# A change to a kernel

A Trainium2 kernel in Tile. Each change is traced through the code before it is run; then its result is given, and at the end why.

## The inputs

From the reference program:

~~~python
D_MODEL = 2048
BATCH = 1
SEQ = 256
DEPTH = 1
MIX_WIDTH = D_MODEL
ATTN_WIDTH = MIX_WIDTH // 2
SSM_WIDTH = MIX_WIDTH - ATTN_WIDTH
HEAD_DIM = 64
N_Q_HEADS = ATTN_WIDTH // HEAD_DIM
KV_RATIO = 8
N_KV_HEADS = N_Q_HEADS // KV_RATIO
KV_DIM = N_KV_HEADS * HEAD_DIM
WINDOW = 128
SSM_GROUP = 16
N_SSM_GROUPS = SSM_WIDTH // SSM_GROUP
STATE = 64
IN_COLS = ATTN_WIDTH + 2 * KV_DIM + SSM_WIDTH
D_FF = ((8 * D_MODEL // 3 + 255) // 256) * 256
CONV_WIDTH = 3
EPS = 1e-6
NEG = -1e30
kernel_name = "hybrid_swa_s5_convffn_sandwich_adaln"
_drawn_inputs = setup_inputs
def setup_inputs(seed: int = 0) -> dict:
    key = jax.random.key(seed)
    ks = jax.random.split(key, 32)
    nrm = jax.random.normal
    G, P, H = N_SSM_GROUPS, STATE, SSM_GROUP
    return {
        "x": nrm(ks[0], (BATCH, SEQ, D_MODEL), jnp.float32),
        "c": nrm(ks[1], (BATCH, D_MODEL), jnp.float32),
        "w_ada": nrm(ks[2], (DEPTH, D_MODEL, 6 * D_MODEL), jnp.float32) * (0.5 * D_MODEL ** -0.5),
        "b_ada": nrm(ks[3], (DEPTH, 6 * D_MODEL), jnp.float32) * 0.02,
        "g_pre_mix": 1.0 + 0.1 * nrm(ks[4], (DEPTH, D_MODEL), jnp.float32),
        "g_post_mix": 1.0 + 0.1 * nrm(ks[5], (DEPTH, D_MODEL), jnp.float32),
        "w_in": nrm(ks[6], (DEPTH, D_MODEL, IN_COLS), jnp.float32) * D_MODEL ** -0.5,
        "attn_sinks": nrm(ks[7], (DEPTH, N_Q_HEADS), jnp.float32),
        "lam_re": -0.5 + 0.01 * nrm(ks[8], (DEPTH, G, P), jnp.float32),
        "lam_im": jnp.pi * jnp.arange(P, dtype=jnp.float32)[None, None, :]
                  + 0.01 * nrm(ks[9], (DEPTH, G, P), jnp.float32),
        "log_step": jax.random.uniform(ks[10], (DEPTH, G), jnp.float32,
                                       minval=math.log(1e-3), maxval=math.log(1e-1)),
        "ssm_b_re": nrm(ks[11], (DEPTH, G, P, H), jnp.float32) * (2 * H) ** -0.5,
        "ssm_b_im": nrm(ks[12], (DEPTH, G, P, H), jnp.float32) * (2 * H) ** -0.5,
        "ssm_c_re": nrm(ks[13], (DEPTH, G, H, P), jnp.float32) * 0.5,
        "ssm_c_im": nrm(ks[14], (DEPTH, G, H, P), jnp.float32) * 0.5,
        "ssm_d": nrm(ks[15], (DEPTH, G, H), jnp.float32),
        "w_glu": nrm(ks[16], (DEPTH, SSM_WIDTH, SSM_WIDTH), jnp.float32) * SSM_WIDTH ** -0.5,
        "g_attn_out": 1.0 + 0.1 * nrm(ks[17], (DEPTH, ATTN_WIDTH), jnp.float32),
        "g_ssm_out": 1.0 + 0.1 * nrm(ks[18], (DEPTH, SSM_WIDTH), jnp.float32),
        "w_out": nrm(ks[19], (DEPTH, MIX_WIDTH, D_MODEL), jnp.float32) * MIX_WIDTH ** -0.5,
        "g_pre_ffn": 1.0 + 0.1 * nrm(ks[20], (DEPTH, D_MODEL), jnp.float32),
        "g_post_ffn": 1.0 + 0.1 * nrm(ks[21], (DEPTH, D_MODEL), jnp.float32),
        "w_up": nrm(ks[22], (DEPTH, D_MODEL, 2 * D_FF), jnp.float32) * D_MODEL ** -0.5,
        "conv_w": nrm(ks[23], (DEPTH, CONV_WIDTH, 2 * D_FF), jnp.float32) * CONV_WIDTH ** -0.5,
        "conv_b": nrm(ks[24], (DEPTH, 2 * D_FF), jnp.float32) * 0.01,
        "w_down": nrm(ks[25], (DEPTH, D_FF, D_MODEL), jnp.float32) * D_FF ** -0.5,
    }
def setup_inputs(seed=0):
    import zlib
    import numpy as np
    out = dict(_drawn_inputs(seed))
    spreads = {}
    factors = {'attn_sinks': 3.227, 'lam_re': 8.0, 'conv_b': 7.389}
    for name, (base, spread) in spreads.items():
        noise = np.random.default_rng([zlib.crc32(name.encode()), seed]).standard_normal(out[name].shape)
        drawn = base * np.exp(spread * noise) if base else spread * noise
        out[name] = __import__('jax').numpy.asarray(drawn.astype(out[name].dtype))
    for name, factor in factors.items():
        out[name] = (out[name] * factor).astype(out[name].dtype)
    return out
~~~

## The kernel

This version passes the check below.

~~~python
import math
from contextlib import ExitStack
import concourse.bass as bass
import concourse.tile as tile
from concourse import mybir
from concourse._compat import with_exitstack
F32 = mybir.dt.float32
F32R = mybir.dt.float32r
AF = mybir.ActivationFunctionType
ALU = mybir.AluOpType
AX = mybir.AxisListType
PSUM = bass.MemoryType.PSUM
DRAM = bass.MemoryType.DRAM
P = 128
D = 2048
KD = D // P
S = 256
FF = 5632
KF = FF // P
HD = 64
T = 8
NC = S // T
NQ = 32
SH = 16
EPS = 1e-6
NEG = -1e30
MAGIC = 12582912.0
TWO_PI = 2.0 * math.pi
TP1 = 6.28125
TP2 = 0.0019350051879882812
TP3 = TWO_PI - TP1 - TP2
SH_M, SC_M, GT_M, SH_F, SC_F, GT_F = range(6)
C1 = {}
_off = 0
for _n, _w in (("cT", 16), ("ident", 128), ("bT", 96), ("g_pre_mix", 16), ("g_pre_ffn", 16), ("g_post_ffn", 16),
               ("g_attn", 8), ("g_ssm", 8), ("sinks", 16), ("lam_re", 32), ("lam_im", 32), ("log_step", 32)):
    C1[_n] = (_off, _w)
    _off += _w
C1W = _off
def dap(ap, offset, dims):
    return bass.AP(tensor=ap.tensor, offset=ap.offset + offset, ap=[list(d) for d in dims])
@with_exitstack
def decoder_layer(ctx: ExitStack, tc: tile.TileContext, i, out, dbg=None, upto=99):
    nc = tc.nc
    ctx.enter_context(tc.manual_schedule(engines={mybir.EngineType.SP}))
    V, A, G, PE = nc.vector, nc.scalar, nc.gpsimd, nc.tensor
    const = ctx.enter_context(tc.tile_pool(name="const", bufs=1, reuse_waits="tile"))
    rawp = ctx.enter_context(tc.tile_pool(name="rawp", bufs=5, reuse_waits="tile"))
    keep = ctx.enter_context(tc.tile_pool(name="keep", bufs=1, reuse_waits="tile"))
    dram = ctx.enter_context(tc.tile_pool(name="dram", bufs=1, space=DRAM))
    psum = ctx.enter_context(tc.tile_pool(name="psum", bufs=1, space=PSUM))
    def bank(b, name):
        return psum.tile([P, 512], F32, tag=f"b{b}", name=name)
    cnt = [0]
    def raw(src, cols, name, q=None):
        cnt[0] += 1
        t = rawp.tile([P, 2048], F32, tag="raw", name=f"{name}_{cnt[0]}")
        (q or nc.sync).dma_start(t[:, :cols], src)
        return t
    def show(name, ap):
        if dbg is not None and name in dbg:
            nc.sync.dma_start(dbg[name], ap)
    c1 = const.tile([P, C1W], F32, name="c1")
    nc.sync.dma_start(c1, i["consts"])
    def col(name):
        o_, w_ = C1[name]
        return c1[:, o_:o_ + w_]
    ident = col("ident")
    x1 = keep.tile([P, 2, D], F32, tag="x", name="x1")
    nc.sync.dma_start(x1, i["x"])
    stat = const.tile([P, 64], F32, name="stat")
    neg_half = const.tile([P, 2], F32, name="neg_half")
    V.memset(neg_half, -0.5)
    ones = const.tile([P, P], F32, name="ones")
    V.memset(ones, 1.0)
    e_col = const.tile([P, NQ], F32, name="e_col")
    V.memset(e_col, math.e)
    csil = const.tile([P, KD], F32, name="csil")
    A.activation(csil, col("cT"), AF.Exp, scale=-1.0)
    V.tensor_scalar_add(csil, csil, 1.0)
    V.reciprocal(csil, csil)
    V.tensor_mul(csil, csil, col("cT"))
    cbc = keep.tile([P, D], F32, tag="cbc", name="cbc")
    def bcast_rows(src_cols, dst, b0):
        for n4 in range(4):
            ps = bank(b0 + n4 % 2, "ps_bc")
            for j in range(4):
                k = 4 * n4 + j
                PE.matmul(ps[:, j * P:(j + 1) * P], lhsT=src_cols[:, k:k + 1].to_broadcast([P, P]), rhs=ident,
                          start=True, stop=True)
            A.copy(dst[:, n4 * 512:(n4 + 1) * 512], ps)
    bcast_rows(csil, cbc, 6)
    ada = const.tile([P, 6 * KD], F32, name="ada")
    def ada_granule(vec, m):
        t = raw(i["w_ada"][vec, m], 2048, f"ada{vec}")
        V.tensor_tensor_reduce(t, t, cbc, 1.0, 0.0, ALU.mult, ALU.add,
                               accum_out=ada[:, vec * KD + m:vec * KD + m + 1])
    def acol(vec, m):
        return ada[:, vec * KD + m:vec * KD + m + 1]
    bp1 = const.tile([P, 6 * KD], F32, name="bp1")
    V.tensor_scalar_add(bp1, col("bT"), 1.0)
    shift = const.tile([P, 2, KD], F32, name="shift")
    scale = const.tile([P, 2, KD], F32, name="scale")
    def scale_col(which, vec, g, m):
        V.tensor_scalar(scale[:, which, m:m + 1], acol(vec, m), bp1[:, vec * KD + m:vec * KD + m + 1],
                        col(g)[:, m:m + 1], ALU.add, ALU.mult)
    def shift_col(which, vec, m):
        V.tensor_add(shift[:, which, m:m + 1], acol(vec, m), col("bT")[:, vec * KD + m:vec * KD + m + 1])
    def rstd_of(dst, sums, width, n):
        V.tensor_scalar(dst, sums, 1.0 / n, EPS, ALU.mult, ALU.add)
        G.tensor_tensor(dst, dst, neg_half[:, :width], ALU.pow)
    def act_affine(dst, src, s_, b_, *ops):
        A.activation(dst, src, AF.Identity, scale=s_, bias=b_)
    act = ctx.enter_context(tc.tile_pool(name="act", bufs=1, reuse_waits="tile"))
    s1 = ExitStack()
    p1 = s1.enter_context(tc.tile_pool(name="p1", bufs=1, reuse_waits="tile"))
    p2 = s1.enter_context(tc.tile_pool(name="p2", bufs=1, reuse_waits="tile"))
    hT = [act.tile([P, 8, S], F32, tag=f"A{j}", name=f"hT{j}") for j in range(2)]
    xn = p1.tile([P, 2, D], F32, tag="Z0", name="xn")
    for tt in range(2):
        A.activation(xn[:, tt], x1[:, tt], AF.Square, accum_out=stat[:, tt:tt + 1])
    rstd_of(stat[:, 2:4], stat[:, 0:2], 2, D)
    for tt in range(2):
        A.activation(xn[:, tt], x1[:, tt], AF.Copy, scale=stat[:, 2 + tt:3 + tt])
    for k in range(0, KD, 2):
        ps = bank(6 + (k // 2) % 2, "ps_xt")
        for kk in range(2):
            for tt in range(2):
                PE.transpose(ps[:, kk * S + tt * P:kk * S + (tt + 1) * P], xn[:, tt, (k + kk) * P:(k + kk + 1) * P], ident)
        A.copy(hT[k // 8][:, k % 8:k % 8 + 2].rearrange("p a b -> p (a b)"), ps)
    t1 = p1.tile([P, 4096], F32, tag="Z1", name="t1")
    t1o = [0]
    def tmp1(*dims):
        n = math.prod(dims)
        t = t1[:, t1o[0]:t1o[0] + n]
        t1o[0] += n
        if len(dims) > 1:
            names = "abcd"[:len(dims)]
            t = t.rearrange(f"p ({' '.join(names)}) -> p {' '.join(names)}", **dict(zip(names, dims)))
        return t
    b_in = tmp1(2, NQ, SH)
    G.dma_start(b_in, i["ssm_b"])
    b_re, b_im = b_in[:, 0], b_in[:, 1]
    lr, li = col("lam_re"), col("lam_im")
    dt, mag, ang, nn, rr, ab, sn, cs = (tmp1(NQ) for _ in range(8))
    G.tensor_tensor(dt, e_col, col("log_step"), ALU.pow)
    V.tensor_mul(mag, lr, dt)
    G.tensor_tensor(mag, e_col, mag, ALU.pow)
    V.tensor_mul(ang, li, dt)
    V.tensor_scalar(nn, ang, 1.0 / TWO_PI, MAGIC, ALU.mult, ALU.add)
    V.tensor_scalar_add(nn, nn, -MAGIC)
    V.scalar_tensor_tensor(rr, nn, -TP1, ang, ALU.mult, ALU.add)
    V.scalar_tensor_tensor(rr, nn, -TP2, rr, ALU.mult, ALU.add)
    V.scalar_tensor_tensor(rr, nn, -TP3, rr, ALU.mult, ALU.add)
    V.tensor_scalar(rr, rr, 3.1415925, -3.1415925, ALU.min, ALU.max)
    V.scalar_tensor_tensor(ab, rr, -1.0, rr, ALU.mult, ALU.max)
    half_pi = const.tile([P, 1], F32, name="half_pi")
    V.memset(half_pi, math.pi / 2)
    A.activation(sn, rr, AF.Sin)
    A.activation(cs, ab, AF.Sin, scale=-1.0, bias=half_pi)
    pw = [const.tile([P, NQ, T + 1], F32, name=f"pw{r}") for r in range(3)]
    V.memset(pw[0][:, :, 0:1], 1.0)
    V.memset(pw[1][:, :, 0:1], 0.0)
    V.tensor_mul(pw[0][:, :, 1], mag, cs)
    V.tensor_mul(pw[1][:, :, 1], mag, sn)
    ptmp = tmp1(NQ, 4)
    for n in (1, 2, 4):
        t = ptmp[:, :, :n]
        sr = pw[0][:, :, n:n + 1].to_broadcast([P, NQ, n])
        si = pw[1][:, :, n:n + 1].to_broadcast([P, NQ, n])
        zr, zi = (pw[r][:, :, 1:n + 1] for r in range(2))
        orr, oi = (pw[r][:, :, n + 1:2 * n + 1] for r in range(2))
        V.tensor_mul(orr, zr, sr)
        V.tensor_mul(t, zi, si)
        V.tensor_sub(orr, orr, t)
        V.tensor_mul(oi, zr, si)
        V.tensor_mul(t, zi, sr)
        V.tensor_add(oi, oi, t)
    V.tensor_scalar_mul(pw[2], pw[1], -1.0)
    rv = [tmp1(NQ, T) for r in range(2)]
    for j in range(T):
        for r in range(2):
            G.tensor_copy(rv[r][:, :, j], pw[r][:, :, T - j])
    den, t0, am1, fr, fi = (tmp1(NQ) for _ in range(5))
    a_re, a_im = pw[0][:, :, 1], pw[1][:, :, 1]
    V.tensor_mul(den, lr, lr)
    V.tensor_mul(t0, li, li)
    V.tensor_add(den, den, t0)
    V.reciprocal(den, den)
    V.tensor_scalar_add(am1, a_re, -1.0)
    V.tensor_mul(fr, am1, lr)
    V.tensor_mul(t0, a_im, li)
    V.tensor_add(fr, fr, t0)
    V.tensor_mul(fr, fr, den)
    V.tensor_mul(fi, a_im, lr)
    V.tensor_mul(t0, am1, li)
    V.tensor_sub(fi, fi, t0)
    V.tensor_mul(fi, fi, den)
    bb = p1.tile([P, 2, NQ, SH], F32, name="bb")
    btmp = tmp1(NQ, SH)
    frb = fr.unsqueeze(2).to_broadcast([P, NQ, SH])
    fib = fi.unsqueeze(2).to_broadcast([P, NQ, SH])
    V.tensor_mul(bb[:, 0], b_re, frb)
    V.tensor_mul(btmp, b_im, fib)
    V.tensor_sub(bb[:, 0], bb[:, 0], btmp)
    V.tensor_mul(bb[:, 1], b_im, frb)
    V.tensor_mul(btmp, b_re, fib)
    V.tensor_add(bb[:, 1], bb[:, 1], btmp)
    QN = 4
    def cmul(dst, p_re, p_im, m_re, m_im, op, tmp):
        V.tensor_mul(dst, p_re, m_re)
        V.tensor_mul(tmp, p_im, m_im)
        V.tensor_tensor(dst, dst, tmp, op)
    def bp(t):
        return t.unsqueeze(3).to_broadcast([P, QN, T, SH])
    def bm(t):
        return t.unsqueeze(2).to_broadcast([P, QN, T, SH])
    W = p1.tile([P, NQ, 2, P], F32, tag="WM", name="W")
    tmp = tmp1(QN, T, SH)
    def w_chunk(qc):
        qs = slice(qc * QN, (qc + 1) * QN)
        wt = act.tile([P, 2, QN, T, SH], F32, tag=f"B{qc % 2}", name=f"wt{qc}")
        rr_, ri_ = rv[0][:, qs], rv[1][:, qs]
        br_, bi_ = bb[:, 0, qs], bb[:, 1, qs]
        cmul(wt[:, 0], bp(rr_), bp(ri_), bm(br_), bm(bi_), ALU.subtract, tmp)
        cmul(wt[:, 1], bp(rr_), bp(ri_), bm(bi_), bm(br_), ALU.add, tmp)
        for q2 in range(QN // 2):
            ps = bank(7, "ps_wt")
            for qq in range(2):
                for r in range(2):
                    PE.transpose(ps[:, (qq * 2 + r) * P:(qq * 2 + r + 1) * P],
                                 wt[:, r, q2 * 2 + qq].rearrange("p a b -> p (a b)"), ident)
            q = qc * QN + q2 * 2
            A.copy(W[:, q:q + 2].rearrange("p a b c -> p (a b c)"), ps)
    czd = p2.tile([P, 2048], F32, tag="X", name="czd")
    c_in = czd[:, 0:1024].rearrange("p (a b c) -> p a b c", a=2, b=NQ)
    ztmp = czd[:, 1152:1664].rearrange("p (a b c) -> p a b c", a=QN, b=T)
    G.dma_start(c_in, i["ssm_c"])
    Z = []
    def z_chunk(qc):
        if qc == 0:
            Z.extend(p1.tile([P, NQ, T, SH], F32, tag=f"Z{r}", name=f"Z{r}") for r in range(2))
        qs = slice(qc * QN, (qc + 1) * QN)
        pr, pi, pn = (pw[r][:, qs, :T] for r in range(3))
        cr_, ci_ = c_in[:, 0, qs], c_in[:, 1, qs]
        cmul(Z[0][:, qs], bp(pr), bp(pi), bm(cr_), bm(ci_), ALU.subtract, ztmp)
        cmul(Z[1][:, qs], bp(pn), bp(pr), bm(cr_), bm(ci_), ALU.subtract, ztmp)
    W_AT = (2, 3, 4, 6, 7, 8, 9, 10)
    Z_AT = (11, 12, 14, 15)
    accA = [bank(b, f"accA{b}") for b in range(7)]
    for k in range(KD):
        ada_granule(SC_M, k)
        ada_granule(SH_M, k)
        wt = raw(i["w_in_a"][k], 1792, "win")
        scale_col(0, SC_M, "g_pre_mix", k)
        shift_col(0, SH_M, k)
        hk = hT[k // 8][:, k % 8]
        A.activation(hk, hk, AF.Identity, scale=scale[:, 0, k:k + 1], bias=shift[:, 0, k:k + 1])
        for ct in range(14):
            PE.matmul(accA[ct // 2][:, (ct % 2) * S:(ct % 2 + 1) * S], lhsT=wt[:, ct * P:(ct + 1) * P], rhs=hk,
                      start=(k == 0 and ct % 2 == 0), stop=(k == KD - 1), skip_group_check=True)
        if k in W_AT:
            w_chunk(W_AT.index(k))
        if k in Z_AT:
            z_chunk(Z_AT.index(k))
    wb, rw = {}, {}
    def ld_winb(k4):
        wb[k4] = raw(i["w_in_b"][k4], 2048, "winb")
    def ld_row(n):
        rw[n] = raw(i["w_row"][n], 2048, "wrow")
    accB = []
    def mm_winb(k4):
        if k4 == 0:
            accB.extend(bank(b, f"accB{b}") for b in range(2))
        wt = wb.pop(k4)
        for kk in range(4):
            k = 4 * k4 + kk
            for ct in range(4):
                PE.matmul(accB[ct // 2][:, (ct % 2) * S:(ct % 2 + 1) * S], lhsT=wt[:, kk * 512 + ct * P:kk * 512 + (ct + 1) * P],
                          rhs=hT[k // 8][:, k % 8], start=(k == 0 and ct % 2 == 0), stop=(k == KD - 1), skip_group_check=True)
    cpad = p2.tile([P, KD, 32], F32, name="cpad")
    G.memset(cpad, 0.0)
    G.tensor_copy(cpad[:, :, 0], csil)
    g1r = const.tile([P, 512], F32, name="g1r")
    rowps = []
    def mm_row(k):
        if k == 0:
            rowps.append(bank(4, "rowps"))
        t = rw.pop(k)
        for j in range(4):
            PE.matmul(rowps[0][32 * j:32 * j + 32, :], lhsT=cpad[:, k], rhs=t[:, j * 512:(j + 1) * 512], start=(k == 0),
                      stop=(k == KD - 1), tile_position=(0, 32 * j), skip_group_check=True)
        if k == KD - 1:
            bg = raw(i["bg_row"], 1024, "bg")
            V.scalar_tensor_tensor(g1r, rowps[0], 1.0, bg[:, :512], ALU.add, ALU.add)
            V.tensor_mul(g1r, g1r, bg[:, 512:1024])
    ld_winb(0)
    ld_winb(1)
    uT = act.tile([P, 8, T, NC], F32, tag="B0", name="uT")
    ud = dram.tile([8, T, SH, 8, NC], F32, name="ud")
    U = act.tile([P, 64, NC], F32, tag="B1", name="U")
    for b in range(4):
        (A.copy if b % 2 == 0 else V.tensor_copy)(
            uT[:, 2 * b:2 * b + 2], accA[b].rearrange("p (m c j) -> p m j c", m=2, j=T))
        for m in (2 * b, 2 * b + 1):
            nc.sync.dma_start(ud[m].rearrange("j h g c -> (h g) j c"), uT[:, m])
    kT = p2.tile([P, S], F32, name="kT")
    vT = p2.tile([P, S], F32, name="vT")
    A.copy(kT, accA[4][:, :S])
    A.copy(vT, accA[4][:, S:])
    mm_winb(0)
    vtok = p2.tile([P, 2, P], F32, name="vtok")
    ps = bank(4, "ps_vt")
    for tt in range(2):
        PE.transpose(ps[:, tt * P:(tt + 1) * P], vT[:, tt * P:(tt + 1) * P], ident)
    A.copy(vtok.rearrange("p a b -> p (a b)"), ps[:, :2 * P])
    ld_winb(2)
    for b in range(4):
        nc.sync.dma_start(U[:, 16 * b:16 * b + 16].rearrange("p (m g) c -> p m (g c)", m=2),
                          ud[2 * b:2 * b + 2].rearrange("m j h g c -> (j h) m (g c)"))
    ld_winb(3)
    for qc in range(len(Z_AT), 8):
        z_chunk(qc)
    mm_winb(1)
    ld_row(0)
    ld_row(1)
    Vs = p2.tile([P, NQ, 2, NC], F32, tag="V", name="Vs")
    for vb in range(4):
        ps = bank((7, 2, 3, 7)[vb], "ps_v")
        for q8 in range(8):
            q = vb * 8 + q8
            for r in range(2):
                o_ = (q8 * 2 + r) * NC
                for g2 in range(2):
                    PE.matmul(ps[g2 * HD:(g2 + 1) * HD, o_:o_ + NC], lhsT=W[:, q, r, g2 * HD:(g2 + 1) * HD],
                              rhs=U[:, 2 * q + g2], start=True, stop=True, tile_position=(0, HD * g2),
                              skip_group_check=True)
        A.copy(Vs[:, vb * 8:vb * 8 + 8].rearrange("p q r c -> p (q r c)"), ps)
    X = p2.tile([P, NQ, 2, NC], F32, tag="X", name="X")
    V.memset(X[:, :, :, 0:1], 0.0)
    V.tensor_copy(X[:, :, :, 1], Vs[:, :, :, 0])
    a8 = p2.tile([P, 2, NQ, 2], F32, name="a8")
    for r in range(2):
        G.tensor_copy(a8[:, 0, :, r], pw[0][:, :, T])
        G.tensor_copy(a8[:, 1, :, r], pw[2 - r][:, :, T])
    st1 = p2.tile([P, NQ, 2], F32, name="st1")
    st2 = p2.tile([P, NQ, 2], F32, name="st2")
    def scan(c0, c1):
        for c in range(c0, c1):
            V.tensor_mul(st1, X[:, :, :, c], a8[:, 0])
            V.tensor_mul(st2, X[:, :, ::-1, c], a8[:, 1])
            V.tensor_add(st1, st1, Vs[:, :, :, c])
            V.tensor_add(X[:, :, :, c + 1], st1, st2)
    t2 = p1.tile([P, 8192], F32, tag="WM", name="t2")
    bd = t2[:, 0:2048].rearrange("p (a b c) -> p a b c", a=2, b=NQ)
    kd = t2[:, 4096:5120].rearrange("p (a b) -> p a b", a=T)
    dd = t2[:, 5120:5248].rearrange("p (a b) -> p a b", a=T)
    G.dma_start(dd, i["d_diag"])
    G.memset(bd, 0.0)
    for g2 in range(2):
        A.copy(bd[g2 * HD:(g2 + 1) * HD, :, :, g2 * SH:(g2 + 1) * SH], bb[g2 * HD:(g2 + 1) * HD])
    def k_half(half):
        ps = bank((2, 3)[half], "ps_k")
        for q8 in range(4):
            for r in range(2):
                for q4 in range(4):
                    q = (half * 4 + q8) * 4 + q4
                    PE.matmul(ps[q4 * 32:(q4 + 1) * 32, q8 * P:(q8 + 1) * P], lhsT=bd[:, r, q],
                              rhs=Z[r][:, q].rearrange("p a b -> p (a b)"), start=(r == 0), stop=(r == 1),
                              tile_position=(0, 32 * q4), skip_group_check=True)
        hs = slice(half * 4, half * 4 + 4)
        A.copy(kd[:, hs].rearrange("p a b -> p (a b)"), ps)
        V.tensor_add(kd[:, hs, :SH], kd[:, hs, :SH], dd[:, hs])
    scan(1, 6)
    k_half(0)
    k_half(1)
    scan(6, 12)
    kdd = dram.tile([T, P, P], F32, name="kdd")
    nc.sync.dma_start(kdd.rearrange("a p b -> p a b"), kd)
    mm_winb(2)
    ld_row(2)
    ld_row(3)
    mm_row(0)
    M = p1.tile([P, 64, P], F32, tag="WM", name="M")
    G.memset(M[:, :32], 0.0)
    G.memset(M[:, 32:], 0.0)
    for ii in range(T):
        nc.sync.dma_start(M[ii * SH:(ii + 1) * SH, :, ii * SH:],
                          dap(kdd, 0, [[P, SH], [SH * P, 64], [1, P - ii * SH]]))
    mm_winb(3)
    scan(12, NC - 1)
    for n in range(4, 10):
        ld_row(n)
        mm_row(n - 3)
    qT = act.tile([P, 8, S], F32, tag="A0", name="qT")
    for b, src in enumerate((accA[5], accA[6], accB[0], accB[1])):
        (V.tensor_copy if b % 2 else A.copy)(qT[:, 2 * b:2 * b + 2].rearrange("p a b -> p (a b)"), src)
    X2 = [p2.tile([P, NQ // 2, 2, 2, NC], F32, tag="V", name="X2a"), act.tile([P, NQ // 2, 2, 2, NC], F32, tag="B0", name="X2b")]
    for half in range(2):
        G.memset(X2[half], 0.0)
        for g2 in range(2):
            rows = slice(g2 * HD, (g2 + 1) * HD)
            A.copy(X2[half][rows, :, :, g2], X[rows, half * 16:half * 16 + 16])
    zy = p2.tile([P, 2, T, 8, SH], F32, tag="X", name="zy")
    for yb in range(4):
        ps = bank((7, 3)[yb % 2], "ps_y")
        for n4 in range(4):
            n = yb * 4 + n4
            cs_ = slice(n4 * P, (n4 + 1) * P)
            for g4 in range(4):
                PE.matmul(ps[32 * g4:32 * g4 + 32, cs_], lhsT=U[:, 4 * n + g4], rhs=M[:, 4 * n + g4], start=True, stop=False,
                          tile_position=(0, 32 * g4), skip_group_check=True)
            for r in range(2):
                for q2 in range(2):
                    q = 2 * n + q2
                    PE.matmul(ps[HD * q2:HD * q2 + HD, cs_], lhsT=X2[q // 16][:, q % 16, r].rearrange("p a b -> p (a b)"),
                              rhs=Z[r][:, q].rearrange("p a b -> p (a b)"), start=False, stop=(r == 1),
                              tile_position=(0, HD * q2), skip_group_check=True)
        n8 = (yb % 2) * 4
        A.activation(zy[:, yb // 2, :, n8:n8 + 4].rearrange("p j n h -> p n j h"),
                     ps.rearrange("p (n j h) -> p n j h", n=4, j=T), AF.Gelu_apprx_tanh)
        ld_row(10 + yb)
        mm_row(7 + yb)
    zT = act.tile([P, 2, 4, NC, T], F32, tag="B1", name="zT")
    def z_part(n):
        ps = bank((7, 3)[n % 2], "ps_z")
        for jj in range(4):
            PE.transpose(ps[:, jj * P:(jj + 1) * P], zy[:, n // 2, (n % 2) * 4 + jj].rearrange("p a b -> p (a b)"), ident)
        for jj in range(4):
            (A.copy if jj % 2 else V.tensor_copy)(
                zT[:, n // 2, :, :, (n % 2) * 4 + jj], ps[:, jj * P:(jj + 1) * P].rearrange("p (a b) -> p a b", a=4))
    mask = p2.tile([P, 3 * P], F32, name="mask")
    G.dma_start(mask, i["mask"])
    ast = p2.tile([P, 16, 6], F32, name="ast")
    prob = {}
    pso = {}
    def att_scores(n):
        hp, h2 = n // 2, n % 2
        hd = hp + 8 * h2
        rows = slice(h2 * HD, (h2 + 1) * HD)
        pss = bank(h2, "ps_s")
        PE.matmul(pss[:, :P], lhsT=qT[rows, hp, :P], rhs=kT[rows, :P], start=True, stop=True)
        PE.matmul(pss[:, P:3 * P], lhsT=qT[rows, hp, P:], rhs=kT[rows, :], start=True, stop=True)
        s_ = p2.tile([P, 3 * P], F32, tag="s", name="s_", bufs=4)
        V.scalar_tensor_tensor(s_, pss[:, :3 * P], HD ** -0.5, mask, ALU.mult, ALU.add)
        st = ast[:, hd]
        sink = col("sinks")[:, hd:hd + 1]
        V.reduce_max(st[:, 0:1], s_[:, :P], axis=AX.X)
        V.reduce_max(st[:, 1:2], s_[:, P:], axis=AX.X)
        V.tensor_scalar(st[:, 0:2], st[:, 0:2], sink, -1.0, ALU.max, ALU.mult)
        A.activation(s_[:, :P], s_[:, :P], AF.Exp, bias=st[:, 0:1], accum_out=st[:, 2:3])
        A.activation(s_[:, P:], s_[:, P:], AF.Exp, bias=st[:, 1:2], accum_out=st[:, 3:4])
        A.activation(st[:, 4:6], st[:, 0:2], AF.Exp, bias=sink)
        V.tensor_add(st[:, 2:4], st[:, 2:4], st[:, 4:6])
        V.reciprocal(st[:, 2:4], st[:, 2:4])
        V.tensor_scalar_mul(s_[:, :P], s_[:, :P], st[:, 2:3])
        V.tensor_scalar_mul(s_[:, P:], s_[:, P:], st[:, 3:4])
        prob[n] = s_
    def att_values(n):
        hp, h2 = n // 2, n % 2
        rows = slice(h2 * HD, (h2 + 1) * HD)
        s_ = prob.pop(n)
        psp = bank((2, 5)[h2], "ps_p")
        for b in range(3):
            PE.transpose(psp[:, b * P:(b + 1) * P], s_[:, b * P:(b + 1) * P], ident)
        pT = p2.tile([P, 3 * P], F32, tag="pT", name="pT", bufs=2)
        A.copy(pT, psp[:, :3 * P])
        if h2 == 0:
            pso[hp] = bank(6, "ps_o")
        cp = dict(tile_position=(0, h2 * HD), skip_group_check=True)
        o = pso[hp]
        PE.matmul(o[rows, :P], lhsT=vtok[:, 0, rows], rhs=pT[:, :P], start=True, stop=True, **cp)
        PE.matmul(o[rows, P:S], lhsT=vtok[:, 0, rows], rhs=pT[:, P:2 * P], start=True, stop=False, **cp)
        PE.matmul(o[rows, P:S], lhsT=vtok[:, 1, rows], rhs=pT[:, 2 * P:], start=False, stop=True, **cp)
        if h2 == 1:
            A.copy(qT[:, hp], pso.pop(hp)[:, :S])
    LAG = 2
    for n in range(16 + LAG):
        if n < 2:
            ld_row(14 + n)
        if n < 16:
            att_scores(n)
        if n < 5:
            mm_row(11 + n)
        if 1 <= n < 5:
            z_part(n - 1)
        if n >= LAG:
            att_values(n - LAG)
        if n >= 4 and n % 2 == 0:
            ada_granule(SC_F, n // 2 - 2)
    att = qT
    def split(hi, lo, src):
        A.copy(hi, src)
        V.tensor_sub(lo, src, hi.bitcast(F32))
    def rms_rows(pools, ps, name):
        ms, r0, t = (p_.tile([P, S], F32, tag=tag, bufs=bufs, name=f"rms_{name}") for p_, tag, bufs in pools)
        V.tensor_scalar(ms, ps, 1.0 / 1024, EPS, ALU.mult, ALU.add)
        A.activation(r0, ms, AF.Sqrt)
        V.reciprocal(r0, r0)
        V.tensor_mul(t, r0, r0)
        V.tensor_mul(t, t, ms)
        V.tensor_scalar(t, t, -0.5, 1.5, ALU.mult, ALU.add)
        V.tensor_mul(r0, r0, t)
        return r0
    psq = bank(4, "psq_a")
    for m in range(8):
        sq = p2.tile([P, S], F32, tag="pT", name="sqa", bufs=2)
        A.activation(sq, att[:, m], AF.Square)
        PE.matmul(psq[:, :S], lhsT=ones, rhs=sq, start=(m == 0), stop=(m == 7))
    r_att = rms_rows(((p2, "s", 4), (p2, "kT", 1), (p2, "s", 4)), psq[:, :S], "att")
    mh = [None, None]
    ml = [None, None]
    mh[0] = act.tile([P, 8, S], F32R, tag="A1", name="mh0")
    ml[0] = act.tile([P, 8, S], F32R, tag="B0", name="ml0")
    for m in range(8):
        V.scalar_tensor_tensor(att[:, m], att[:, m], col("g_attn")[:, m:m + 1], r_att, ALU.mult, ALU.mult)
        if m % 4 == 3:
            sl = slice(m - 3, m + 1)
            split(mh[0][:, sl], ml[0][:, sl], att[:, sl])
    s1.close()
    s2 = ExitStack()
    hilo = [s2.enter_context(tc.tile_pool(name="hilo", bufs=4, reuse_waits="tile"))]
    def hl(src, name, cols=1024):
        h = hilo[0].tile([P, 1024], F32R, tag="hi", name=f"h_{name}")
        l = hilo[0].tile([P, 1024], F32R, tag="lo", name=f"l_{name}")
        split(h[:, :cols], l[:, :cols], src)
        return h, l
    p3 = s2.enter_context(tc.tile_pool(name="p3", bufs=1, reuse_waits="tile"))
    zh = p3.tile([P, 8, S], F32R, name="zh")
    zl = p3.tile([P, 8, S], F32R, name="zl")
    zf = zT.rearrange("p n m c j -> p (n m) (c j)")
    for m in range(0, 8, 2):
        split(zh[:, m:m + 2], zl[:, m:m + 2], zf[:, m:m + 2])
    ssm = p3.tile([P, 8, S], F32, name="ssm")
    psq = bank(7, "psq_s")
    for c2 in range(4):
        wg = raw(i["w_glu"][c2], 2048, "wglu")
        for cc in range(2):
            ct = 2 * c2 + cc
            wh, wl = hl(wg[:, cc * 1024:(cc + 1) * 1024], "glu")
            ps = bank(ct % 4, "ps_g")
            n = 0
            for k in range(8):
                for l_, r_ in ((wh, zh), (wh, zl), (wl, zh)):
                    PE.matmul(ps[:, :S], lhsT=l_[:, k * P:(k + 1) * P], rhs=r_[:, k], start=(n == 0), stop=(n == 23))
                    n += 1
            sg = p3.tile([P, S], F32, tag="sg", name="sg", bufs=2)
            A.activation(sg, ps[:, :S], AF.Sigmoid)
            V.tensor_mul(ssm[:, ct], sg, zf[:, ct])
            sq = p3.tile([P, S], F32, tag="sq", name="sqs", bufs=2)
            A.activation(sq, ssm[:, ct], AF.Square)
            PE.matmul(psq[:, :S], lhsT=ones, rhs=sq, start=(ct == 0), stop=(ct == 7), skip_group_check=True)
    G1 = p3.tile([P, D], F32, name="G1")
    for j in range(4):
        ps = bank(4 + j % 2, "ps_g1")
        PE.matmul(ps, lhsT=ident[:, 32 * j:32 * j + 1].to_broadcast([P, P]), rhs=g1r, start=True, stop=True)
        A.copy(G1[:, j * 512:(j + 1) * 512], ps)
    r_ssm = rms_rows(((p3, "rms0", 1), (p3, "rms1", 1), (p3, "rms2", 1)), psq[:, :S], "ssm")
    mh[1] = act.tile([P, 8, S], F32R, tag="A0", name="mh1")
    ml[1] = act.tile([P, 8, S], F32R, tag="B1", name="ml1")
    for m in range(8):
        V.scalar_tensor_tensor(ssm[:, m], ssm[:, m], col("g_ssm")[:, m:m + 1], r_ssm, ALU.mult, ALU.mult)
        if m % 2:
            split(mh[1][:, m - 1:m + 1], ml[1][:, m - 1:m + 1], ssm[:, m - 1:m + 1])
    show("mh0", mh[0].bitcast(F32))
    show("mh1", mh[1].bitcast(F32))
    def proj_tokens(acc, kk, nk, hi, lo, wh, wl, half, tts=(0, 1)):
        for tt in tts:
            tk = slice(tt * P, (tt + 1) * P)
            for a_, b_, first, last in ((hi, wh, True, False), (hi, wl, False, False), (lo, wh, False, True)):
                for n2 in range(2):
                    PE.matmul(acc[tt * 4 + half * 2 + n2], lhsT=a_[:, tk], rhs=b_[:, n2 * 512:(n2 + 1) * 512],
                              start=(kk == 0 and first), stop=(kk == nk - 1 and last))
    TAIL = 2
    acc = [bank(b, f"mix{b}") for b in range(8)]
    held = []
    for k in range(KD):
        wo = raw(i["w_out"][k], 2048, "wout")
        for half in range(2):
            wh, wl = hl(wo[:, half * 1024:(half + 1) * 1024], "wout")
            args = (acc, k, KD, mh[k // 8][:, k % 8], ml[k // 8][:, k % 8], wh, wl, half)
            if k < KD - TAIL:
                proj_tokens(*args)
            else:
                held.append(args)
        ada_granule(SH_F, k)
        if k < 9:
            ada_granule(SC_F, 7 + k)
        shift_col(1, SH_F, k)
    for k in range(KD):
        scale_col(1, SC_F, "g_pre_ffn", k)
    for tt in range(2):
        for args in held:
            proj_tokens(*args, tts=(tt,))
    def finish_rows(pool, tt, acc, Gr, dst, o):
        cnt[0] += 1
        prod = rawp.tile([P, D], F32, tag="raw", name=f"prod_{cnt[0]}")
        for n in range(4):
            sl = slice(n * 512, (n + 1) * 512)
            junk = pool.tile([P, 512], F32, tag="junk", name="junk", bufs=1)
            A.activation(junk, acc[tt * 4 + n], AF.Square, accum_out=stat[:, o + n:o + n + 1])
            V.tensor_mul(prod[:, sl], acc[tt * 4 + n], Gr[:, sl])
        V.reduce_sum(stat[:, o + 4:o + 5], stat[:, o:o + 4], axis=AX.X)
        rstd_of(stat[:, o + 5:o + 6], stat[:, o + 4:o + 5], 1, D)
        for n in range(4):
            sl = slice(n * 512, (n + 1) * 512)
            V.scalar_tensor_tensor(dst[:, tt, sl], prod[:, sl], stat[:, o + 5:o + 6], x1[:, tt, sl], ALU.mult, ALU.add)
    hx = [(0, "A1"), (1, "A0")], [(0, "B0"), (1, "B1")]
    h2h = [act.tile([P, 8, S], F32R, tag=t, name=f"h2h{t}") for t in ("A1", "A0")]
    h2l = [act.tile([P, 8, S], F32R, tag=t, name=f"h2l{t}") for t in ("B0", "B1")]
    for tt in range(2):
        finish_rows(p3, tt, acc, G1, x1, 8 + 16 * tt)
        o = 16 + 16 * tt
        for n in range(4):
            junk = p3.tile([P, 512], F32, tag="junk", name="junk", bufs=1)
            A.activation(junk, x1[:, tt, n * 512:(n + 1) * 512], AF.Square, accum_out=stat[:, o + n:o + n + 1])
        V.reduce_sum(stat[:, o + 4:o + 5], stat[:, o:o + 4], axis=AX.X)
        rstd_of(stat[:, o + 5:o + 6], stat[:, o + 4:o + 5], 1, D)
        diag = p3.tile([P, P], F32, tag="diag", name="diag", bufs=2)
        V.tensor_scalar_mul(diag, ident, stat[:, o + 5:o + 6])
        for k4 in range(4):
            ps = bank(tt * 4 + k4, "ps_x2")
            for kk in range(4):
                k = k4 * 4 + kk
                PE.matmul(ps[:, kk * P:(kk + 1) * P], lhsT=x1[:, tt, k * P:(k + 1) * P], rhs=diag, start=True, stop=True)
            hf = p3.tile([P, 4, P], F32, tag="hf", name="hf", bufs=2)
            for kk in range(4):
                k = k4 * 4 + kk
                (V.tensor_scalar if kk % 2 else act_affine)(hf[:, kk], ps[:, kk * P:(kk + 1) * P], scale[:, 1, k:k + 1],
                                                            shift[:, 1, k:k + 1], ALU.mult, ALU.add)
            ks = slice((k4 * 4) % 8, (k4 * 4) % 8 + 4)
            tk = slice(tt * P, (tt + 1) * P)
            split(h2h[k4 // 2][:, ks, tk], h2l[k4 // 2][:, ks, tk], hf)
    show("x1", x1)
    show("h2", h2h[0].bitcast(F32))
    s2.close()
    if upto <= 3:
        return
    hilo[0] = ctx.enter_context(tc.tile_pool(name="hilo2", bufs=4, reuse_waits="tile"))
    p4 = ctx.enter_context(tc.tile_pool(name="p4", bufs=1, reuse_waits="tile"))
    ffa = p4.tile([P, KF, S], F32, name="ffa")
    cw = p4.tile([P, 2, KF, 4], F32, name="cw")
    G.dma_start(cw, i["conv"])
    def up_tile(f, vg):
        wu = raw(i["w_up"][f, vg], 2048, "wup")
        ps = bank((2 * f + vg) % 6, "ps_u")
        n = 0
        for half in range(2):
            wh, wl = hl(wu[:, half * 1024:(half + 1) * 1024], "wup")
            for k in range(8):
                for l_, r_ in ((wh, h2h), (wh, h2l), (wl, h2h)):
                    PE.matmul(ps[:, :S], lhsT=l_[:, k * P:(k + 1) * P], rhs=r_[half][:, k], start=(n == 0), stop=(n == 47))
                    n += 1
        w_ = cw[:, vg, f]
        y = p4.tile([P, S], F32, tag=f"y{vg}", name=f"y{vg}", bufs=2)
        A.activation(y, ps[:, :S], AF.Identity, scale=w_[:, 2:3], bias=w_[:, 3:4])
        V.scalar_tensor_tensor(y[:, 1:], ps[:, :S - 1], w_[:, 1:2], y[:, 1:], ALU.mult, ALU.add)
        V.scalar_tensor_tensor(y[:, 2:], ps[:, :S - 2], w_[:, 0:1], y[:, 2:], ALU.mult, ALU.add)
        return y
    for f in range(KF):
        yv = up_tile(f, 0)
        yg = up_tile(f, 1)
        A.activation(yg, yg, AF.Gelu_apprx_tanh)
        V.tensor_mul(ffa[:, f], yg, yv)
        if 4 <= f < 4 + KD:
            ada_granule(GT_F, f - 4)
    show("ffa", ffa)
    if upto <= 4:
        return
    g2c = p4.tile([P, KD], F32, name="g2c")
    V.tensor_add(g2c, ada[:, GT_F * KD:], bp1[:, GT_F * KD:])
    V.tensor_mul(g2c, g2c, col("g_post_ffn"))
    G2 = p4.tile([P, D], F32, name="G2")
    bcast_rows(g2c, G2, 6)
    acc = [bank(b, f"dn{b}") for b in range(8)]
    held = []
    for f in range(KF):
        wd = raw(i["w_down"][f], 2048, "wdn")
        fh = p4.tile([P, S], F32R, tag="fh", name="fh", bufs=3)
        fl = p4.tile([P, S], F32R, tag="fl", name="fl", bufs=3)
        split(fh, fl, ffa[:, f])
        for half in range(2):
            wh, wl = hl(wd[:, half * 1024:(half + 1) * 1024], "wdn")
            args = (acc, f, KF, fh, fl, wh, wl, half)
            if f < KF - TAIL:
                proj_tokens(*args)
            else:
                held.append(args)
    for tt in range(2):
        for args in held:
            proj_tokens(*args, tts=(tt,))
        finish_rows(p4, tt, acc, G2, x1, 48 + 8 * tt)
        nc.sync.dma_start(out[tt * P:(tt + 1) * P], x1[:, tt])
def _layout(x, c, w_ada, b_ada, g_pre_mix, g_post_mix, w_in, attn_sinks, lam_re, lam_im, log_step, ssm_b_re, ssm_b_im,
            ssm_c_re, ssm_c_im, ssm_d, w_glu, g_attn_out, g_ssm_out, w_out, g_pre_ffn, g_post_ffn, w_up, conv_w, conv_b,
            w_down):
    import numpy as np
    a = {}
    f32 = np.float32
    def cols(v):
        return v.reshape(-1, P).T
    def state(v):
        return v.reshape(NQ, 2, HD).transpose(1, 2, 0).reshape(P, NQ)
    pair = np.concatenate([np.concatenate([np.arange(HD) + h * HD for h in (m, m + 8)]) for m in range(8)])
    feat = np.arange(1024).reshape(8, 8, SH).transpose(0, 2, 1).reshape(-1)
    zfeat = (np.arange(2)[:, None, None, None] * 32 + np.arange(4)[None, :, None, None]
             + np.arange(8)[None, None, :, None] * 4) * SH + np.arange(SH)
    zfeat = zfeat.reshape(-1)
    parts = {
        "cT": cols(c[0]), "ident": np.eye(P, dtype=f32), "bT": cols(b_ada[0]), "g_pre_mix": cols(g_pre_mix[0]),
        "g_pre_ffn": cols(g_pre_ffn[0]), "g_post_ffn": cols(g_post_ffn[0]), "g_attn": cols(g_attn_out[0][pair]),
        "g_ssm": cols(g_ssm_out[0][zfeat]), "sinks": np.broadcast_to(attn_sinks[0][None], (P, 16)),
        "lam_re": state(lam_re[0]), "lam_im": state(lam_im[0]),
        "log_step": state(np.broadcast_to(log_step[0][:, None], (64, HD))),
    }
    a["consts"] = np.concatenate([parts[n] for n in C1], axis=1)
    a["x"] = x[0].reshape(2, P, D).transpose(1, 0, 2)
    a["w_ada"] = w_ada[0].T.reshape(6, KD, P, D)
    w = w_in[0]
    wq, wk, wv, wu = w[:, :1024][:, pair], w[:, 1024:1152], w[:, 1152:1280], w[:, 1280:]
    wu = wu[:, feat]
    a["w_in_a"] = np.concatenate([wu, wk, wv, wq[:, :512]], axis=1).reshape(KD, P, 1792)
    def state4(v):
        return v.reshape(NQ, 2, HD, SH).transpose(1, 2, 0, 3).reshape(P, 1, NQ, SH)
    a["ssm_b"] = np.concatenate([state4(v) for v in (ssm_b_re[0], ssm_b_im[0])], axis=1)
    a["ssm_c"] = np.concatenate([state4(v.transpose(0, 2, 1)) for v in (ssm_c_re[0], ssm_c_im[0])], axis=1)
    d = np.zeros((64, SH, SH), f32)
    d[:, np.arange(SH), np.arange(SH)] = ssm_d[0]
    a["d_diag"] = d.reshape(T, P, SH).transpose(1, 0, 2)
    a["w_in_b"] = wq[:, 512:].reshape(4, 4, P, 512).transpose(0, 2, 1, 3).reshape(4, P, 2048)
    qi, kj = np.arange(P)[:, None], np.arange(P)[None, :]
    own, prev = np.where(kj <= qi, 0.0, NEG), np.where(kj > qi, 0.0, NEG)
    a["mask"] = np.concatenate([own, prev, own], axis=1).astype(f32)
    a["w_row"] = w_ada[0][:, GT_M * D:(GT_M + 1) * D].reshape(KD, P, D)
    bg = np.zeros((P, 2, 512), f32)
    bg[::32, 0] = b_ada[0][2 * D:3 * D].reshape(4, 512)
    bg[::32, 1] = g_post_mix[0].reshape(4, 512)
    a["bg_row"] = bg.reshape(P, 1024)
    wg = w_glu[0][zfeat][:, zfeat]
    a["w_glu"] = wg.reshape(8, P, 4, 2, P).transpose(2, 1, 3, 0, 4).reshape(4, P, 2048)
    rows = np.concatenate([pair, 1024 + zfeat])
    a["w_out"] = w_out[0][rows].reshape(KD, P, D)
    a["w_up"] = w_up[0].reshape(KD, P, 2, KF, P).transpose(3, 2, 1, 0, 4).reshape(KF, 2, P, 2048)
    cv = np.concatenate([conv_w[0], conv_b], axis=0)
    a["conv"] = cv.reshape(4, 2, KF, P).transpose(3, 1, 2, 0)
    a["w_down"] = w_down[0].reshape(KF, P, D)
    return {k: np.ascontiguousarray(v) for k, v in a.items()}
def kernel(**inputs):
    import concourse.bacc as bacc
    import numpy as np
    from concourse.bass_utils import run_bass_kernel_spmd
    nc = bacc.Bacc("TRN2", target_bir_lowering=False, num_devices=1)
    arrays, args = {}, {}
    for name, a in _layout(**{k: np.asarray(v) for k, v in inputs.items()}).items():
        arrays[f"in_{name}_dram"] = a
        args[name] = nc.dram_tensor(f"in_{name}_dram", a.shape, mybir.dt.from_np(a.dtype), kind="ExternalInput").ap()
    out = nc.dram_tensor("out_0_dram", (S, D), F32, kind="ExternalOutput").ap()
    with tile.TileContext(nc, schedule_with_timeline_sim=True) as tc:
        decoder_layer(tc, args, out)
    r = run_bass_kernel_spmd(nc, [arrays], core_ids=[0])
    return r.results[0]["out_0_dram"].reshape(1, S, D)
~~~

## The check

Each version is built for the chip and then run in the instruction-level simulator with its race detector on. The run must end, and the outputs must be finite and agree with the reference within bounds. A version can fail by a data race, a semaphore race, a deadlock, NaN or inf, wrong values, a read of memory that it has not written, or a refusal by the build. The simulator fills memory that was never written with NaN and refuses most reads of bytes that still belong to an earlier tile. Tile gives a tile its slot at its first write; tiles of one tag take their slots in the order in which the code first writes them, while other ready work may be reordered; a deadlock over slots is found when the kernel is built.

## Change 1, to the kernel above

~~~diff
--- before.py
+++ after.py
@@ -196,7 +196,7 @@
     V.tensor_mul(t0, am1, li)
     V.tensor_sub(fi, fi, t0)
     V.tensor_mul(fi, fi, den)
-    bb = p1.tile([P, 2, NQ, SH], F32, name="bb")
+    bb = p1.tile([P, 2, NQ, SH], F32, tag="bb", name="bb")
     btmp = tmp1(NQ, SH)
     frb = fr.unsqueeze(2).to_broadcast([P, NQ, SH])
     fib = fi.unsqueeze(2).to_broadcast([P, NQ, SH])
@@ -249,13 +249,14 @@
     Z_AT = (11, 12, 14, 15)
     accA = [bank(b, f"accA{b}") for b in range(7)]
     for k in range(KD):
-        ada_granule(SC_M, k)
-        ada_granule(SH_M, k)
-        wt = raw(i["w_in_a"][k], 1792, "win")
-        scale_col(0, SC_M, "g_pre_mix", k)
-        shift_col(0, SH_M, k)
         hk = hT[k // 8][:, k % 8]
-        A.activation(hk, hk, AF.Identity, scale=scale[:, 0, k:k + 1], bias=shift[:, 0, k:k + 1])
+        with tc.high_priority():
+            ada_granule(SC_M, k)
+            ada_granule(SH_M, k)
+            wt = raw(i["w_in_a"][k], 1792, "win")
+            scale_col(0, SC_M, "g_pre_mix", k)
+            shift_col(0, SH_M, k)
+            A.activation(hk, hk, AF.Identity, scale=scale[:, 0, k:k + 1], bias=shift[:, 0, k:k + 1])
         for ct in range(14):
             PE.matmul(accA[ct // 2][:, (ct % 2) * S:(ct % 2 + 1) * S], lhsT=wt[:, ct * P:(ct + 1) * P], rhs=hk,
                       start=(k == 0 and ct % 2 == 0), stop=(k == KD - 1), skip_group_check=True)
@@ -267,7 +268,7 @@
     def ld_winb(k4):
         wb[k4] = raw(i["w_in_b"][k4], 2048, "winb")
     def ld_row(n):
-        rw[n] = raw(i["w_row"][n], 2048, "wrow")
+        rw[n] = raw(i["w_row"][n // KD, n % KD], 2048, "wrow")
     accB = []
     def mm_winb(k4):
         if k4 == 0:
@@ -283,14 +284,24 @@
     G.tensor_copy(cpad[:, :, 0], csil)
     g1r = const.tile([P, 512], F32, name="g1r")
     rowps = []
-    def mm_row(k):
+    def mm_row(n):
+        k = n % KD
         if k == 0:
             rowps.append(bank(4, "rowps"))
-        t = rw.pop(k)
+        t = rw.pop(n)
+        ps = rowps[-1]
         for j in range(4):
-            PE.matmul(rowps[0][32 * j:32 * j + 32, :], lhsT=cpad[:, k], rhs=t[:, j * 512:(j + 1) * 512], start=(k == 0),
+            PE.matmul(ps[32 * j:32 * j + 32, :], lhsT=cpad[:, k], rhs=t[:, j * 512:(j + 1) * 512], start=(k == 0),
                       stop=(k == KD - 1), tile_position=(0, 32 * j), skip_group_check=True)
-        if k == KD - 1:
+        if n == 2 * KD - 1:
+            s2r = rawp.tile([P, 2048], F32, tag="raw", name="s2r")
+            A.copy(s2r[:, :512], ps)
+            pc = bank(4, "ps_s2")
+            for j in range(4):
+                PE.matmul(pc[:, j * 4:j * 4 + 4], lhsT=s2r[:, j * P:(j + 1) * P], rhs=ident[:, 0:P:32], start=True, stop=True)
+            V.tensor_copy(ada[:, SC_F * KD:(SC_F + 1) * KD].rearrange("p (a b) -> p b a", a=4),
+                          pc[:, :KD].rearrange("p (b a) -> p b a", b=4))
+        elif k == KD - 1:
             bg = raw(i["bg_row"], 1024, "bg")
             V.scalar_tensor_tensor(g1r, rowps[0], 1.0, bg[:, :512], ALU.add, ALU.add)
             V.tensor_mul(g1r, g1r, bg[:, 512:1024])
@@ -304,26 +315,19 @@
             uT[:, 2 * b:2 * b + 2], accA[b].rearrange("p (m c j) -> p m j c", m=2, j=T))
         for m in (2 * b, 2 * b + 1):
             nc.sync.dma_start(ud[m].rearrange("j h g c -> (h g) j c"), uT[:, m])
+    for b in range(4):
+        nc.sync.dma_start(U[:, 16 * b:16 * b + 16].rearrange("p (m g) c -> p m (g c)", m=2),
+                          ud[2 * b:2 * b + 2].rearrange("m j h g c -> (j h) m (g c)"))
+    ld_winb(2)
+    ld_winb(3)
+    for n in range(3):
+        ld_row(n)
     kT = p2.tile([P, S], F32, name="kT")
     vT = p2.tile([P, S], F32, name="vT")
     A.copy(kT, accA[4][:, :S])
     A.copy(vT, accA[4][:, S:])
-    mm_winb(0)
-    vtok = p2.tile([P, 2, P], F32, name="vtok")
-    ps = bank(4, "ps_vt")
-    for tt in range(2):
-        PE.transpose(ps[:, tt * P:(tt + 1) * P], vT[:, tt * P:(tt + 1) * P], ident)
-    A.copy(vtok.rearrange("p a b -> p (a b)"), ps[:, :2 * P])
-    ld_winb(2)
-    for b in range(4):
-        nc.sync.dma_start(U[:, 16 * b:16 * b + 16].rearrange("p (m g) c -> p m (g c)", m=2),
-                          ud[2 * b:2 * b + 2].rearrange("m j h g c -> (j h) m (g c)"))
-    ld_winb(3)
     for qc in range(len(Z_AT), 8):
         z_chunk(qc)
-    mm_winb(1)
-    ld_row(0)
-    ld_row(1)
     Vs = p2.tile([P, NQ, 2, NC], F32, tag="V", name="Vs")
     for vb in range(4):
         ps = bank((7, 2, 3, 7)[vb], "ps_v")
@@ -351,14 +355,13 @@
             V.tensor_mul(st2, X[:, :, ::-1, c], a8[:, 1])
             V.tensor_add(st1, st1, Vs[:, :, :, c])
             V.tensor_add(X[:, :, :, c + 1], st1, st2)
-    t2 = p1.tile([P, 8192], F32, tag="WM", name="t2")
-    bd = t2[:, 0:2048].rearrange("p (a b c) -> p a b c", a=2, b=NQ)
-    kd = t2[:, 4096:5120].rearrange("p (a b) -> p a b", a=T)
-    dd = t2[:, 5120:5248].rearrange("p (a b) -> p a b", a=T)
+    bd = act.tile([P, 2, NQ, 2 * SH], F32, tag="B0", name="bd")
+    dd = p2.tile([P, T, SH], F32, name="dd")
     G.dma_start(dd, i["d_diag"])
     G.memset(bd, 0.0)
     for g2 in range(2):
         A.copy(bd[g2 * HD:(g2 + 1) * HD, :, :, g2 * SH:(g2 + 1) * SH], bb[g2 * HD:(g2 + 1) * HD])
+    kd = p1.tile([P, T, P], F32, tag="bb", name="kd")
     def k_half(half):
         ps = bank((2, 3)[half], "ps_k")
         for q8 in range(4):
@@ -371,27 +374,31 @@
         hs = slice(half * 4, half * 4 + 4)
         A.copy(kd[:, hs].rearrange("p a b -> p (a b)"), ps)
         V.tensor_add(kd[:, hs, :SH], kd[:, hs, :SH], dd[:, hs])
-    scan(1, 6)
+    M = p1.tile([P, 64, P], F32, tag="WM", name="M")
+    for n in range(4):
+        G.memset(M[:, n * 16:n * 16 + 16], 0.0)
+    scan(1, NC - 1)
+    mm_winb(0)
+    mm_winb(1)
     k_half(0)
     k_half(1)
-    scan(6, 12)
     kdd = dram.tile([T, P, P], F32, name="kdd")
     nc.sync.dma_start(kdd.rearrange("a p b -> p a b"), kd)
+    vtok = p2.tile([P, 2, P], F32, name="vtok")
+    ps = bank(4, "ps_vt")
+    for tt in range(2):
+        PE.transpose(ps[:, tt * P:(tt + 1) * P], vT[:, tt * P:(tt + 1) * P], ident)
+    A.copy(vtok.rearrange("p a b -> p (a b)"), ps[:, :2 * P])
     mm_winb(2)
-    ld_row(2)
-    ld_row(3)
-    mm_row(0)
-    M = p1.tile([P, 64, P], F32, tag="WM", name="M")
-    G.memset(M[:, :32], 0.0)
-    G.memset(M[:, 32:], 0.0)
+    mm_winb(3)
+    for n in range(3, 6):
+        ld_row(n)
     for ii in range(T):
         nc.sync.dma_start(M[ii * SH:(ii + 1) * SH, :, ii * SH:],
                           dap(kdd, 0, [[P, SH], [SH * P, 64], [1, P - ii * SH]]))
-    mm_winb(3)
-    scan(12, NC - 1)
-    for n in range(4, 10):
+    for n in range(6, 9):
         ld_row(n)
-        mm_row(n - 3)
+        mm_row(n - 6)
     qT = act.tile([P, 8, S], F32, tag="A0", name="qT")
     for b, src in enumerate((accA[5], accA[6], accB[0], accB[1])):
         (V.tensor_copy if b % 2 else A.copy)(qT[:, 2 * b:2 * b + 2].rearrange("p a b -> p (a b)"), src)
@@ -419,8 +426,6 @@
         n8 = (yb % 2) * 4
         A.activation(zy[:, yb // 2, :, n8:n8 + 4].rearrange("p j n h -> p n j h"),
                      ps.rearrange("p (n j h) -> p n j h", n=4, j=T), AF.Gelu_apprx_tanh)
-        ld_row(10 + yb)
-        mm_row(7 + yb)
     zT = act.tile([P, 2, 4, NC, T], F32, tag="B1", name="zT")
     def z_part(n):
         ps = bank((7, 3)[n % 2], "ps_z")
@@ -476,18 +481,17 @@
             A.copy(qT[:, hp], pso.pop(hp)[:, :S])
     LAG = 2
     for n in range(16 + LAG):
-        if n < 2:
-            ld_row(14 + n)
         if n < 16:
             att_scores(n)
-        if n < 5:
-            mm_row(11 + n)
-        if 1 <= n < 5:
-            z_part(n - 1)
         if n >= LAG:
             att_values(n - LAG)
-        if n >= 4 and n % 2 == 0:
-            ada_granule(SC_F, n // 2 - 2)
+        if n in (8, 9, 10, 11):
+            z_part(n - 8)
+        for m in (2 * n, 2 * n + 1):
+            if m + 9 < 32:
+                ld_row(m + 9)
+            if m + 3 < 32:
+                mm_row(m + 3)
     att = qT
     def split(hi, lo, src):
         A.copy(hi, src)
@@ -584,8 +588,6 @@
             else:
                 held.append(args)
         ada_granule(SH_F, k)
-        if k < 9:
-            ada_granule(SC_F, 7 + k)
         shift_col(1, SH_F, k)
     for k in range(KD):
         scale_col(1, SC_F, "g_pre_ffn", k)
@@ -731,7 +733,7 @@
     qi, kj = np.arange(P)[:, None], np.arange(P)[None, :]
     own, prev = np.where(kj <= qi, 0.0, NEG), np.where(kj > qi, 0.0, NEG)
     a["mask"] = np.concatenate([own, prev, own], axis=1).astype(f32)
-    a["w_row"] = w_ada[0][:, GT_M * D:(GT_M + 1) * D].reshape(KD, P, D)
+    a["w_row"] = w_ada[0].reshape(KD, P, 6, D).transpose(2, 0, 1, 3)[[GT_M, SC_F]]
     bg = np.zeros((P, 2, 512), f32)
     bg[::32, 0] = b_ada[0][2 * D:3 * D].reshape(4, 512)
     bg[::32, 1] = g_post_mix[0].reshape(4, 512)
~~~

### Trace

1. Hunks in order.
- `bb` gets `tag="bb"` in p1 (bufs=1), 4 KiB per partition.
- k loop: the ada granules, the `win` load, the scale and shift columns and the `hk` affine move under `tc.high_priority()`; tag `raw`.
- `ld_row` indexes `w_row[n // KD, n % KD]`.
- `mm_row(n)`: bank 4 is reopened at n=16; at n=31 come `s2r` (tag `raw`), `ps_s2` (bank 4) and a write of the SC_F columns of `ada`.
- U loads, `ld_winb(2)`, `ld_winb(3)` and `ld_row(0..2)` move up; `mm_winb(0)`, `mm_winb(1)` and `vtok` move down.
- `t2` goes; `bd` goes to act tag B0, `dd` is a new p2 tile, `kd` takes tag `bb`.
- `M` memsets (tag WM) come earlier; `scan` runs in one piece; `ld_row(3..8)`, `mm_row(0..2)`.
- y loop loses its row loads and row matmuls.
- Attention loop: `z_part` at n=8..11, `ld_row(m+9)`, `mm_row(m+3)`.
- SC_F granules are removed; the `w_row` layout becomes [2, KD, P, D].

2. Slots of tag `raw`. The pool is `rawp = ... tc.tile_pool(name="rawp", bufs=5, ...)`, so five slots. A tile takes its slot at the DMA in `raw` and gives it back after its last reader. First writes follow code order. After the k loop that order is winb0, winb1, winb2, winb3, row0, row1, row2, row3, row4, row5, row6, row7, row8, row9, and so on.
Readers: winb k4 is read only by `mm_winb(k4)`; row n only by `mm_row(n)`.

3. First stretch. Is it a cycle that seven loads (winb0..3, row0..2) are written before `mm_winb(0)`? winb0..3 and row0 take five slots once the k-loop tiles go. row1 waits for one winb release, row2 for a second. `mm_winb(0)` needs winb0, `hT`, and banks 0 and 1, which the `uT` copies of `accA[0]` and `accA[1]` free. The ps_v matmuls ahead of it on PE need `U`. The U DMAs now stand before `ld_winb(2)` on `nc.sync`, so no blocked row load precedes them. `kdd` is issued on SP after `ld_row(2)`; that load needs `mm_winb(1)`, which stands before `k_half(0)` and does not need `kdd`. This stretch resolves: row1 and row2 take the slots of winb0 and winb1.

4. Second stretch. `mm_winb(2)` and `mm_winb(3)` free two slots; live tiles are row0, row1, row2. Then `for n in range(3, 6): ld_row(n)`. row3 and row4 fill the pool: row0..row4 hold all five slots. row5 needs a release, and the only possible one is `mm_row(0)`, which the code writes later, in `for n in range(6, 9): ld_row(n); mm_row(n - 6)`.
`mm_row(0)` needs `cpad`, row0 and bank 4 (`rowps`, after `ps_vt`, freed by the `vtok` copy). None of these depends on row5, row6 or the M DMAs. If PE may take `mm_row(0)` as ready work, row0 is released, row5 loads, and the M DMAs behind it on SP proceed. On PE nothing before `mm_row(0)` reads `M`; the ps_y matmuls come after `mm_row(2)`. So by data dependence `mm_row(0)` frees row5, `mm_row(1)` frees row6, `mm_row(2)` frees row7.

5. Third stretch. Does row8 get a slot? After `mm_row(0..2)` the live tiles are row3..row7. `ld_row(8)` needs `mm_row(3)`, written in the attention loop at n=0 (m=0) after `att_scores(0)`. Before it in code on PE stand the y loop matmuls, which need `M`; the M DMAs precede `ld_row(6)` on SP, so the stalled row8 does not hold them. `mask` arrives by `G.dma_start`, not SP. `mm_row(3)` runs, and row8 loads. In general the code writes `ld_row(m+9)` before `mm_row(m+3)`, which counts seven tiles in code order, but row j needs only `mm_row(j-5)`, and `mm_row(j-5)` needs row j-5, already resident. With SP kept in code order by `manual_schedule(engines={SP})`, each load merely stalls. Nothing else on SP is needed by PE in this loop.

6. Middle trips. At m=12 (n=6) `ld_row(21)` is written, then `mm_row(15)`, which contains `bg = raw(i["bg_row"], 1024, "bg")`. The tag order is therefore row16, ..., row21, bg, row22. Count the slots: after `mm_row(15)` releases row15, row16..row20 hold the five slots. row21 needs the release of row16, that is `mm_row(16)`.
`mm_row(16)` has k=0 and opens `rowps.append(bank(4, "rowps"))`. The psum pool has bufs=1, so tag b4 has one slot, held by `rowps[0]`. Its last reader is `V.scalar_tensor_tensor(g1r, rowps[0], 1.0, bg[:, :512], ...)`, which needs `bg`. `bg` must be first written after row21, since tiles of one tag are first written in code order, and it also stands behind row21 on the SP queue.
The cycle: row21 waits for a `raw` slot; slots are held by row16..row20; their readers `mm_row(16..20)` write the second `rowps`, which waits for bank 4; bank 4 waits for the `g1r` op; that op waits for `bg`; `bg` waits for row21. Even without the ordering, `bg` would find no free slot once row16..row20 are resident. No reordering of other work breaks this, because no other reader of those five tiles exists. This is a deadlock over slots, which the build finds.

7. Contrast of counts. In the earlier version the rows ended at 15; the second bank-4 group is what closes the loop here.

8. Remaining places.
- Tag `bb`: `kd` is first written in `k_half`, after the `bb` readers (`w_chunk`, the `bd` copies); both are 4096 bytes. No cycle, since `bd` is complete before the ps_k matmuls.
- Tag B0: uT, bd, X2b in order; `bd` waits for the `ud` stores, X2b for the ps_k matmuls. Size 2·32·32·4 = 8 KiB, equal to the slot.
- Tag WM: `M` waits for `W`'s readers, the ps_v matmuls.
- Space grows only by `dd`, 512 bytes.
- Layout: `transpose(2, 0, 1, 3)[[GT_M, SC_F]]` gives [2, KD, P, D]; index 0 equals the old slice.
- n=31: `rowps` partition 32a, column c holds feature 512a+c. `pc[p, 4j+a] = s2r[32a, 128j+p]`, feature 512a+128j+p, column m=4a+j. The copy maps `pc` (b a) to `ada` (a b), column 4a+b, which matches `acol(SC_F, m)`. All 128 partitions of `ps` are written by the four column tiles.
- `z_part` at n=8..11 uses banks 7 and 3, tag B1 after `U`'s last read in the y loop.

9. Weighing. The values and the new tags check out, and the stalls of steps 3 to 5 resolve by dependence. If the builder were stricter about those, the result would also be a slot deadlock. The cycle of step 6 among row21, `bg`, bank 4 and `mm_row(16)` holds on every schedule and is met at build time, before any simulated race or value check. The forecast is a deadlock.

Verdict before the run: it deadlocks (chance of passing: 3 in 100).

### Result

The version deadlocked.

~~~text
DeadlockException: Deadlock detected!
Tile wrow_74_1751 (needed by I-1752, InstDMACopy from kernel.py::58) is waiting for a slot of tag 'raw' of pool 'rawp' (bufs=5); all of that tag's slots are held by wrow_69_1646, wrow_70_1677, wrow_71_1683, wrow_72_1714, wrow_73_1720.
Tile rowps_1763 (needed by I-1764, InstMatmult from kernel.py::294) is waiting for a slot of tag 'b4' of pool 'psum' (bufs=1); all of that tag's slots are held by rowps_1353.
Tile sqa_2142 (needed by I-2143, InstActivation from kernel.py::512) is waiting for a slot of tag 'pT' of pool 'p2' (bufs=2); all of that tag's slots are held by sqa_2136, sqa_2139.
If the tiles on a line above must be live at the same time, raise bufs= for their tag or give some of them another tag.
  line 760, in kernel: with tile.TileContext(nc, schedule_with_timeline_sim=True) as tc:
~~~

## Trying a fix

Step 6 found it. `wrow_74` is row21, and `wrow_69` to `wrow_73` are row16 to row20. `rowps_1763` is the second row group, and `rowps_1353` the first, still waiting for `bg` behind row21. The `sqa_2142` line follows from blocked bank 4. `bg` must precede row16.

~~~diff
--- before.py
+++ after.py
@@ -270,4 +270,6 @@
     def ld_row(n):
         rw[n] = raw(i["w_row"][n // KD, n % KD], 2048, "wrow")
+        if n == KD - 1:
+            rw["bg"] = raw(i["bg_row"], 1024, "bg")
     accB = []
     def mm_winb(k4):
@@ -303,5 +305,5 @@
                           pc[:, :KD].rearrange("p (b a) -> p b a", b=4))
         elif k == KD - 1:
-            bg = raw(i["bg_row"], 1024, "bg")
+            bg = rw.pop("bg")
             V.scalar_tensor_tensor(g1r, rowps[0], 1.0, bg[:, :512], ALU.add, ALU.add)
             V.tensor_mul(g1r, g1r, bg[:, 512:1024])
~~~

The tag order becomes row15, `bg`, row16, so `mm_row(15)` can finish with at most row16 to row18 resident beside its two tiles. The `g1r` operations then free `bg` and bank 4, and `mm_row(16)` can run. No space is added. `s2r` comes after row31 and needs only earlier rows released. The remaining risk is a hidden race or a fault in the SC_F transposition, whose indices and strides agree on recount. Chance of passing: 88 in 100.

The patched version passed the check.

The run confirms that the early `bg` load breaks the cycle, and step 8's SC_F path passes; nothing was run on a chip. The patch cures the fault for the check. It gives up one `raw` slot of row prefetch while `bg` waits. "`bg` must precede row16" is too strict: placed between row19 and row20, `bg` would still find the fifth slot. "needs only earlier rows released" holds for the slot of `s2r` alone: its first write also reads the result of `mm_row(31)`'s matmuls. The passing run points to no other place.

## Why change 1 failed

The deciding rule is that a tile takes its slot at its first write, in code order within a tag, and keeps it until its last reader. The check's text gives the order; `bufs=5` for `raw` and `bufs=1` for `b4` stand in the code.

The `bg` lines also stand in the original kernel. There `bg` followed row 15 directly in the tag, and no later row needed bank 4.

On a chip. The build stops while the instructions are being ordered, so no program exists and nothing reaches a chip.

The trace in hindsight. Step 6 decided it; its holders and its waiter match the message.

Step 5 is false in "Nothing else on SP is needed by PE in this loop": `bg` loads on `nc.sync` and gates bank 4, as step 6 then shows. Step 5 is also false in "each load merely stalls": row 21 needs `mm_row(16)`, which needs bank 4 as well as its resident row.

Steps 3 to 5 leaned on `manual_schedule`. The stall at row 21 settles that the earlier row waits resolve. The patched version keeps step 8's tags and SC_F mapping, so they hold in the simulator. The trace named no second fault, and the run showed none.

To carry over. When loads of one tag are written further ahead than `bufs` allows, list for each resident tile what its reader waits on, including a single-slot PSUM tag. If the resident tiles fill every slot of the tag, their readers all wait for one thing, such as that PSUM slot, and that thing needs a tile of the same load tag first written later in the code, the slots form a cycle.
